# A change to a kernel

A Trainium2 kernel in raw Bass for eight cores. Each change is traced through the code before it is run; then its result is given, and at the end why.

## The inputs

From the reference program:

~~~python
D_MODEL = 1024
BATCH = 2
SEQ = 16384
DEPTH = 2
DEC_BATCH = 8
DEC_SEQ = 16
PAST_LEN = 1024
CHUNK = 64
WINDOW = 128
N_WIN_CHUNKS = WINDOW // CHUNK
HEAD_DIM = 64
N_Q_HEADS = 8
N_KV_HEADS = 2
GROUP = N_Q_HEADS // N_KV_HEADS
ATTN_WIDTH = N_Q_HEADS * HEAD_DIM
KV_WIDTH = N_KV_HEADS * HEAD_DIM
POOL_WINDOWS = (2, 4, 8, 16)
N_POOL_GROUPS = 4
POOL_WIDTH = 512
POOL_GROUP_DIM = POOL_WIDTH // N_POOL_GROUPS
POOL_MAXW = max(POOL_WINDOWS)
POOL_HIST = POOL_MAXW - 1
N_BRANCHES = 2
IN_WIDTH = ATTN_WIDTH + 2 * KV_WIDTH + POOL_WIDTH + N_BRANCHES * D_MODEL
D_FF = 2816
CONV_WIDTH = 3
CONV_HIST = CONV_WIDTH - 1
EPS = 1e-6
NEG_INF = -1e30
kernel_name = "hybrid_streaming_swa_pool_convffn_step"
def setup_inputs(seed: int = 0) -> dict:
    key = jax.random.key(seed)
    ks = jax.random.split(key, 24)
    def nrm(k, shape, scale):
        return jax.random.normal(k, shape, jnp.float32) * scale
    return {
        'x_prompt': nrm(ks[0], (BATCH, SEQ, D_MODEL), 1.0),
        'x_sample': nrm(ks[1], (DEC_BATCH, DEC_SEQ, D_MODEL), 1.0),
        'cache_k': nrm(ks[2], (DEPTH, DEC_BATCH, WINDOW, N_KV_HEADS, HEAD_DIM), 1.0),
        'cache_v': nrm(ks[3], (DEPTH, DEC_BATCH, WINDOW, N_KV_HEADS, HEAD_DIM), 1.0),
        'state_pool': nrm(ks[4], (DEPTH, DEC_BATCH, POOL_HIST, POOL_WIDTH), 1.0),
        'state_conv': nrm(ks[5], (DEPTH, DEC_BATCH, CONV_HIST, 2 * D_FF), 1.0),
        'norm_mix': 1.0 + nrm(ks[6], (DEPTH, D_MODEL), 0.05),
        'w_in': nrm(ks[7], (DEPTH, D_MODEL, IN_WIDTH), D_MODEL ** -0.5),
        'q_norm': 1.0 + nrm(ks[8], (DEPTH, HEAD_DIM), 0.05),
        'k_norm': 1.0 + nrm(ks[9], (DEPTH, HEAD_DIM), 0.05),
        'sinks': nrm(ks[10], (DEPTH, N_Q_HEADS), 1.0),
        'w_pool': nrm(ks[11], (DEPTH, N_POOL_GROUPS, POOL_GROUP_DIM, POOL_GROUP_DIM), POOL_GROUP_DIM ** -0.5),
        'pool_scale': 1.0 + nrm(ks[12], (DEPTH, POOL_WIDTH), 0.05),
        'w_br_attn': nrm(ks[13], (DEPTH, ATTN_WIDTH, D_MODEL), ATTN_WIDTH ** -0.5),
        'w_br_pool': nrm(ks[14], (DEPTH, POOL_WIDTH, D_MODEL), POOL_WIDTH ** -0.5),
        'gate_bias': nrm(ks[15], (DEPTH, N_BRANCHES, D_MODEL), 0.01),
        'w_out': nrm(ks[16], (DEPTH, D_MODEL, D_MODEL), D_MODEL ** -0.5),
        'norm_ffn': 1.0 + nrm(ks[17], (DEPTH, D_MODEL), 0.05),
        'w_up': nrm(ks[18], (DEPTH, D_MODEL, 2 * D_FF), D_MODEL ** -0.5),
        'conv_w': nrm(ks[19], (DEPTH, CONV_WIDTH, 2 * D_FF), CONV_WIDTH ** -0.5),
        'conv_b': nrm(ks[20], (DEPTH, 2 * D_FF), 0.01),
        'w_down': nrm(ks[21], (DEPTH, D_FF, D_MODEL), D_FF ** -0.5),
    }
~~~

## The kernel

This version passes the check below. Parts that the changes do not touch are left out, as marked.

~~~python
from contextlib import ExitStack
import numpy as np
import concourse.bass as bass
import concourse.mybir as mybir
from concourse.bass_utils import run_bass_kernel_spmd
F32 = mybir.dt.float32
BF16 = mybir.dt.bfloat16
ACTF = mybir.ActivationFunctionType
ALU = mybir.AluOpType
NCORES = 8
D = 1024
KT = 8
OWN = 4096
HALO = 384
TS = 16
TP = HALO + OWN
TT = TP + TS
EPS = 1e-6
DFF = 2816
NCH = 44
NJ = 22
PVL = 222
NXS = 4
NWS = 12
NFG = 9
FW = 480
# ... lines 27 to 33 stand in the diff
        self.out = None
        self.ins = ()
        self.kw = {}
    def _take(self, what, kw, *names):
        self.what, self.out, self.ins, self.kw = what, kw["out"], [kw[n] for n in names if n in kw], kw
    def matmul(self, **kw):
        self._take("matmul", kw, "lhsT", "rhs")
    def transpose(self, **kw):
        self._take("transpose", kw, "in_")
    def activation(self, **kw):
# ... lines 44 to 50 left out
    def tensor_copy(self, **kw):
        self._take("tensor_copy", kw, "in_")
# ... lines 53 to 56 left out
    def memset(self, out, value):
        self._take("memset", {"out": out})
def _free(ap):
    return int(np.prod(ap.shape[1:]))
TABLE_OF = {ACTF.Gelu: "gelu", ACTF.Tanh: "tanh", ACTF.Ln: "log", ACTF.Exp: "log"}
TO_PE, TO_OTHER, DRAIN, TABLE = 144, 100, 160, 1280
SWITCH, RUN_PV = 100, 580.0
DMA_START, DMA_END, DMA_RATE = 1400, 600, 280.0
def _estimate(op):
    p = _Probe()
    op.fn(p)
    n = _free(p.out)
# ... lines 69 to 75 stand in the diff
    if op.eng == "pe":
        if p.what == "transpose":
            return 56.0
        n = _free(p.ins[1])
        if p.ins[1].dtype == F32:
            return n * 4 / 2.4
        c = max(n / 2.4 + 2.5, 25.0)
        return c * 0.76 if p.ins[0].shape[0] == 64 and n >= 256 else c
    if op.eng == "act":
        op.table = TABLE_OF.get(p.kw["func"])
        return n * 0.835 + (260 if psum and "bias" in p.kw else 165)
    if op.eng == "dve":
        op.shared = len(p.ins) == 2 and not psum
        if p.what == "tensor_copy" and p.ins[0].dtype == BF16:
            return n * 0.5 + 160
        return n / 0.96 + 165
    op.shared = True
    return n * (2.2 if p.what == "tensor_tensor" else 1.0) + 100
class Sched:
    ENGS = ["pe", "act", "dve", "pool", "sp"]
    def __init__(self, nc, es, nsem=4):
        self.nc = nc
        self.es = es
        self.ops = []
# ... lines 100 to 102 left out
        for e in self.ENGS:
# ... lines 104 to 109 left out
    def region(self, res, lo, hi, phase):
        for other, (l2, h2, p2) in self.ranges.items():
            if p2 != phase and lo < h2 and l2 < hi:
                self.over.setdefault(res, []).append(other)
                self.over.setdefault(other, []).append(res)
        self.ranges[res] = (lo, hi, phase)
    def op(self, eng, fn, reads=(), writes=()):
        o = _Op()
        o.alias = tuple(dict.fromkeys(x for r in writes for x in self.over.get(r, ())))
        o.eng = eng; o.fn = fn; o.reads = tuple(reads); o.writes = tuple(writes)
        o.kind = "op"; o.stream = None; o.is_output = False
        o.waits = []; o.signal = False; o.sig = None; o.K = None; o.epoch = self.epoch
        o.gidx = len(self.ops)
        o.chain = None
        o.span = None
        o.half = False
        self.ops.append(o)
        return o
    def dma(self, eng, fn, reads=(), writes=(), stream=None, is_output=False, chain=None):
        o = self.op(eng, fn, reads, writes)
        o.chain = chain
        o.kind = "dma"
        o.stream = stream
        o.is_output = is_output
        if stream not in self.stream_sem:
            self.stream_sem[stream] = self.es.enter_context(self.nc.semaphore(f"dsem_{stream}"))
            self.stream_cnt[stream] = 0
        o.sidx = self.stream_cnt[stream]
        self.stream_cnt[stream] += 1
        if is_output:
            self.out_streams.add(stream)
        return o
    def _edges(self):
# ... lines 143 to 145 left out
        for op in self.ops:
            deps = {}
            for r in op.reads:
# ... lines 149 to 151 left out
                if r.startswith("ps"):
                    for rd in readers.get(r, ()):
                        if rd.eng != op.eng:
                            deps[rd] = True
            for wr in op.writes + op.alias:
                w = last_writer.get(wr)
                if w is not None:
                    deps[w] = True
                for rd in readers.get(wr, ()):
                    if rd is not op:
                        deps[rd] = True
            if op.kind == "dma":
                prev = stream_last.get(op.stream)
# ... lines 165 to 167 left out
                c = op.chain
                while c is not None:
                    deps.pop(c, None)
                    c = c.chain
            for r in op.reads:
                readers.setdefault(r, []).append(op)
            for wr in op.writes:
                last_writer[wr] = op
                readers[wr] = []
            op.preds = list(deps)
    def arrange(self):
        self._edges()
        since = {e: [] for e in self.ENGS}
        for op in self.ops:
            op.cost = _estimate(op)
            op.succ = []
            op.after = [] if op.chain is None else [op.chain]
            if op.kind == "dma" or op.eng == "sp":
                op.after += since[op.eng]
                since[op.eng] = [op]
            else:
# ... lines 189 to 200 stand in the diff
                if p.kind != "dma" and p.eng == "pe" and op.eng == "pe":
                    t = max(t, p.start + p.cost)
                else:
                    t = max(t, p.end + (TO_PE if op.eng == "pe" else TO_OTHER))
# ... lines 205 to 225 stand in the diff
            pend[e].remove(pick)
            op = pick[2]
            if op.table is not None and op.table != table:
                t += TABLE
                table = op.table
            if e == "pe" and op.half != halves:
                t += SWITCH
                halves = op.half
            op.start = t
            if op.shared:
# ... lines 236 to 249 stand in the diff
        readers = {}
        stream_last = {}
        eng_ops = {e: [] for e in self.ENGS}
        eng_K = {e: {} for e in self.ENGS}
        for op in self.ops:
            deps = {}
            for r in op.reads:
                w = last_writer.get(r)
                if w is not None:
                    deps[w] = "raw"
                if r.startswith("ps"):
                    for rd in readers.get(r, ()):
                        if rd.eng != op.eng and rd not in deps:
                            deps[rd] = "rar"
            for wr in op.writes:
                w = last_writer.get(wr)
                if w is not None and w not in deps:
                    deps[w] = "waw"
                for rd in readers.get(wr, ()):
                    if rd is not op and rd not in deps:
                        deps[rd] = "war"
            for al in op.alias:
                w = last_writer.get(al)
                if w is not None and w not in deps:
                    deps[w] = "waw"
                for rd in readers.get(al, ()):
                    if rd is not op and rd not in deps:
                        deps[rd] = "war"
            if op.kind == "dma":
                prev = stream_last.get(op.stream)
# ... lines 280 to 282 left out
                c = op.chain
                while c is not None:
                    deps.pop(c, None)
                    c = c.chain
            for r in op.reads:
# ... lines 288 to 321 left out
        for e in self.ENGS:
            for op in eng_ops[e]:
                if op.kind == "dma":
                    op.sig = (self.stream_sem[op.stream], 16 * (op.sidx + 1), 16)
                elif op.signal:
                    sem = self.eng_sems[e][op.epoch % self.nsem]
                    c = cnt.get(id(sem), 0) + 1
# ... lines 329 to 331 left out
    def emit(self):
# ... lines 333 to 335 left out
        def run(eh, name):
            for op in eng_ops[name]:
                for Dp in op.waits:
                    eh.wait_ge(Dp.sig[0], Dp.sig[1])
                ins = op.fn(eh)
                if op.sig is not None:
                    ins.then_inc(op.sig[0], op.sig[2])
# ... lines 343 to 345 left out
        with nc.Block() as block:
            @block.tensor
            def _(e):
                run(e, "pe")
            @block.scalar
            def _(e):
                run(e, "act")
            @block.vector
            def _(e):
                run(e, "dve")
            @block.gpsimd
            def _(e):
                run(e, "pool")
            @block.sync
            def _(e):
                run(e, "sp")
class Banks:
# ... lines 363 to 366 left out
        self.busy = set()
    def get(self):
        free = [b for b in range(self.n) if b not in self.busy]
        b = min(free, key=lambda x: self.rel[x])
        self.busy.add(b)
        return b
    def pair(self):
# ... lines 374 to 387 left out
UNITS = MIX_UNITS + FFN_UNITS
NU = len(UNITS)
UIDX = {n: i for i, (n, _) in enumerate(UNITS)}
def build_nc():
    nc = bass.Bass("TRN2", target_bir_lowering=False)
    def din(name, shape, dt=F32):
        return nc.dram_tensor(name, list(shape), dt, kind="ExternalInput").ap()
    def dout(name, shape, dt=F32):
        return nc.dram_tensor(name, list(shape), dt, kind="ExternalOutput").ap()
    xT = din("xT", [KT, 128, TT])
    x0p = din("x0p", [4, 128, 2, HALO + TS])
    wun = din("wun", [2 * NU, 128, 4096])
    wpt_d = din("wpt", [2, 128, 512])
    pvec = din("pvec", [128, 2 * PVL])
    expA_d = din("expA", [128, 8, 128])
    expB_d = din("expB", [128, 8, 128])
    invc_d = din("invc", [128, 4, 16])
    ident_d = din("ident", [128, 128])
    hv_d = din("hv", [128, 1])
    ckT_d = din("ckT", [2, 128, 128])
    cktm_d = din("cktm", [2, 128, 128])
    cv_d = din("cv", [2, 128, 2, 64])
    sph_d = din("sph", [2, 128, 4, 16])
# ... lines 411 to 422 left out
    x1 = nc.dram_tensor("x1", [KT, 128, TT], F32, kind="Internal").ap()
    wb = nc.dram_tensor("wb", [2 * NU, 128, 4096], BF16, kind="Internal").ap()
    es = ExitStack()
    with es:
        S = Sched(nc, es)
# ... lines 428 to 431 left out
        def alloc(name, shape, dt, phase="c"):
# ... lines 433 to 440 left out
        pv = sb("pv", [128, 2 * PVL], F32)
        hgb = sb("hgb", [128, 32], F32)
        esink = sb("esink", [128, 16], F32)
        epst = sb("epst", [128, 1], F32)
        hvt = sb("hvt", [128, 1], F32)
        invc = sb("invc_s", [128, 4, 16], F32)
# ... lines 447 to 449 left out
        hists = [sb(f"hists{l}", [128, NCH, 2], F32) for l in range(2)]
        xs = [sb(f"xsl{i}", [128, 2, 512], F32) for i in range(NXS)]
# ... lines 452 to 458 left out
        def su(phase, name, shape, dt, res=None):
# ... lines 460 to 466 left out
        wt = {}
        for n, sz in MIX_UNITS:
# ... lines 469 to 474 left out
        for n, sz in FFN_UNITS[:11]:
# ... lines 476 to 478 left out
        for n, sz in FFN_UNITS[11:]:
            wt[n] = su("f", "w_" + n, [128, sz], BF16)
        actT = su("f", "actT", [128, NJ, FW], BF16, [(f"actT{j}", j * FW * 2, (j + 1) * FW * 2) for j in range(NJ)])
        corr = su("f", "corr", [128, NCH, 2], F32)
        ctmp = su("f", "ctmp", [128, NCH], F32)
# ... lines 484 to 509 left out
        srt = [over(f"srt{i}", f"tg0{i}", 0, [128, 512], F32, "b", [(f"srt{i}", 0, 2048)]) for i in range(2)]
        sq = [over(f"sq{i}", f"tg1{i}", 0, [128, 512], BF16, "b", [(f"sq{i}", 0, 1024)]) for i in range(2)]
        expAB = [su("m", f"exp{i}", [128, 8, 128], F32) for i in range(2)]
        wpt = [su("m", f"wpt{l}", [128, 512], BF16) for l in range(2)]
        kcache = su("m", "kcache", [128, 128], BF16)
        Vcache = su("m", "Vcache", [128, 2, 66], BF16)
        sph = su("m", "sph", [128, 4, 16], F32)
        kg0 = su("m", "kg0", [128, HALO + TS], BF16)
        Vg0 = su("m", "Vg0", [128, 3, 2, 66], BF16, rows("Vg0_", 3, 264))
        Vsam = su("m", "Vsam", [128, 2, 66], BF16)
# ... lines 520 to 546 left out
        psb = es.enter_context(nc.psum_tensor("psb", [128, 8, 512], F32))
        def pr(*bs):
            return [f"ps{b}" for b in bs]
        def pvc(l, off, n=1):
            return pv[:, l * PVL + off: l * PVL + off + n]
        OFF_G = [0, 8]; OFF_GB = 16; OFF_PS = 32
        OFF_CW = [36, 80, 124]; OFF_CB = 168; OFF_GQ = 212; OFF_GK = 213; OFF_SK = 214
        def mm(out, lhsT, rhs, start, stop, reads, writes):
            S.op("pe", lambda e: e.matmul(out=out, lhsT=lhsT, rhs=rhs, start=start, stop=stop), reads=reads, writes=writes)
        def mm_run(mms, reads, writes, span, half=False):
            def run(e):
                for (out, lhsT, rhs, start, stop) in mms:
                    ins = e.matmul(out=out, lhsT=lhsT, rhs=rhs, start=start, stop=stop)
                return ins
            o = S.op("pe", run, reads=reads, writes=writes)
            o.span, o.half = span, half
        def act(out, in_, func, reads, writes, **kw):
            S.op("act", lambda e: e.activation(out=out, in_=in_, func=func, **kw), reads=reads, writes=writes)
        def tt(eng, out, a, b, op, reads, writes):
            S.op(eng, lambda e: e.tensor_tensor(out=out, in0=a, in1=b, op=op), reads=reads, writes=writes)
        def stt(out, a, s, b, op0, op1, reads, writes):
            S.op("dve", lambda e: e.scalar_tensor_tensor(out=out, in0=a, scalar=s, in1=b, op0=op0, op1=op1),
                 reads=reads, writes=writes)
        def copy(eng, out, in_, reads, writes):
            S.op(eng, lambda e: e.tensor_copy(out=out, in_=in_), reads=reads, writes=writes)
        def dma(out, in_, reads, writes, stream, is_output=False, eng="sp", chain=None):
            return S.dma(eng, lambda e: e.dma_start(out=out, in_=in_), reads=reads, writes=writes, stream=stream,
                         is_output=is_output, chain=chain)
        wseq = {"n": 0}
        def wres(n):
            return [f"w_brp{g}" for g in range(4)] if n == "brp" else ["w_" + n]
        def load_first(n, after=()):
            i = UIDX[n]
            sz = UNITS[i][1]
            st = f"wf{wseq['n'] % NWS}"
            wseq["n"] += 1
            h = sz // 2
            c = dma(wt[n][:, 0:h], wun[i, :, 0:h], list(after), wres(n), st, eng="pool")
            dma(wt[n][:, h:sz], wun[i, :, h:sz], [], wres(n), st, eng="pool", chain=c)
        def load_w(l, *ns):
            for n in ns:
                i = l * NU + UIDX[n]
                sz = UNITS[UIDX[n]][1]
                st = f"w{wseq['n'] % NWS}"
                wseq["n"] += 1
                dma(wt[n][:, 0:sz], wb[i, :, 0:sz], [f"wb{i}"], wres(n), st, eng="act")
        castq = [(0, n) for n, _ in FFN_UNITS] + [(1, n) for n, _ in UNITS]
        def cast_next():
            if castq:
                l, n = castq.pop(0)
                i = l * NU + UIDX[n]
# ... lines 598 to 610 stand in the diff
        def res_none(pair, t, n):
            return []
        chunks = {"xm0": [], "xm1": [], "x1": []}
        def res_of(nm):
            def f(pair, t, n):
                out = []
                for (lo, hi, tag) in chunks[nm]:
                    if t < hi and lo < t + n:
                        out.append(f"{nm}_{tag}_{pair}")
                assert out
                return out
            return f
        class NormJob:
            def __init__(self, src, src_res, segs, dst, dres, l, ni, zero=None, lead0=0, keep=None):
                self.keep = keep
                self.src, self.src_res, self.segs, self.dst, self.dres = src, src_res, segs, dst, dres
                self.l, self.ni, self.zero, self.lead0 = l, ni, zero, lead0
# ... lines 628 to 634 stand in the diff
                    if packed is not None:
                        src = packed[p, :, :, A:B]
# ... lines 637 to 645 stand in the diff
                    k = 2 * p + h
                    if self.keep is not None:
                        X, xr, b = self.keep[0][:, k, A:B], f"{self.keep[1]}{p}", k % 3
                    else:
                        i = self.slot[p]
                        X, xr, b = xs[i][:, h, A:B], f"xs{i}", 0 if k == 0 else 1 + k % 2
                    if self.keep is not None and self.keep[2] is not None and h == 1:
                        tt("dve", sqx[b][:, A:B], X, X, ALU.mult, [xr], [f"sqx{b}"])
                    else:
                        act(sqx[b][:, A:B], X, ACTF.Square, [xr], [f"sqx{b}"])
                    if self.keep is None:
                        if k > 0:
                            tt("pool", sqx[0][:, A:B], sqx[0][:, A:B], sqx[b][:, A:B], ALU.add, ["sqx0", f"sqx{b}"], ["sqx0"])
                        continue
                    if k == 0:
                        self.bk = PB.get()
                    mm(psb[:, self.bk, A:B], onesf[:, :], sqx[b][:, A:B], k == 0, k == KT - 1, ["onesf", f"sqx{b}"], pr(self.bk))
            def stat_end(self):
                if self.keep is not None:
                    return
                A, B = self.A, self.B
                copy("pool", nhl[:, 0, A:B], sqx[0][:, A:B], ["sqx0"], ["nh"])
                tt("pool", nhl[:, 1, A:B], sqx[0][:, A:B], nhl[:, 0, A:B], ALU.subtract, ["sqx0", "nh"], ["nl"])
            def root(self):
                A, B = self.A, self.B
                if self.keep is not None:
                    bk = self.bk
                else:
                    bk = PB.get()
                    mm(psb[:, bk, A:B], ones[:, :], nhl[:, 0, A:B], True, False, ["nh", "ones"], pr(bk))
                    mm(psb[:, bk, A:B], ones[:, :], nhl[:, 1, A:B], False, True, ["nl", "ones"], pr(bk))
                self.bk = bk
                act(psb[:, bk, A:B], psb[:, bk, A:B], ACTF.Ln, pr(bk) + ["epst"], pr(bk), bias=epst[:, 0:1], scale=1.0)
                act(psb[:, bk, A:B], psb[:, bk, A:B], ACTF.Exp, pr(bk), pr(bk), scale=-0.5)
            def scale(self, p):
                A, B = self.A, self.B
                if self.keep is not None:
                    X, o, xr = self.keep[0], 2 * p, f"{self.keep[1]}{p}"
                else:
                    i = self.slot[p]
                    X, o, xr = xs[i], 0, f"xs{i}"
                if p == 0 and self.lead0:
                    S.op("dve", lambda e: e.memset(self.dst[:, :, 0:self.lead0], 0.0), writes=[f"{self.dres}_{k}" for k in range(KT)])
# ... lines 689 to 695 stand in the diff
                for p in range(4):
                    self.load(p)
            def scales(self):
                for p in range(4):
                    self.scale(p)
        class MG:
            pass
        def homes(g):
            b = g.par
            g.off = 0
# ... lines 706 to 708 left out
            g.eD = (dT[b], [f"dT{b}_{j}" for j in range(4)])
            g.eM = (mixT, "mixT")
            g.q = (qT, [f"qT{j}" for j in range(4)])
        def mixer_groups(l):
# ... lines 713 to 725 left out
            g.kv = (kg0, "kg0", Vg0, "Vg0_")
# ... lines 727 to 729 left out
            for t in range(1, nt):
                q0 = max(g.C0 - t * 128, 0)
                g.att.append(dict(col=t * 128 + q0, n=128 - q0, q0=q0, nkc=128,
                                  kp=(kg0[:, (t - 1) * 128:t * 128], "kg0"), vp=(Vg0[:, t - 1], f"Vg0_{t - 1}"),
# ... lines 734 to 748 left out
            for i in range(1, OWN // 512 + 1):
# ... lines 750 to 755 left out
                g.kv = (kT[b], f"kT{b}", Vw[b], f"Vw{b}_")
# ... lines 757 to 759 left out
                for t in range(4):
                    if t > 0:
                        kp, vp = (kT[b][:, (t - 1) * 128:t * 128], f"kT{b}"), (Vw[b][:, t - 1], f"Vw{b}_{t - 1}")
                    elif i == 1:
                        kp, vp = (kg0[:, (nt - 1) * 128:nt * 128], "kg0"), (Vg0[:, nt - 1], f"Vg0_{nt - 1}")
                    else:
                        kp, vp = (kT[1 - b][:, 384:512], f"kT{1 - b}"), (Vw[1 - b][:, 3], f"Vw{1 - b}_3")
                    g.att.append(dict(col=t * 128, n=128, q0=0, nkc=128, kp=kp, vp=vp,
                                      kc=(kT[b][:, t * 128:(t + 1) * 128], f"kT{b}"), vc=(Vw[b][:, t], f"Vw{b}_{t}")))
# ... lines 769 to 773 left out
        qkst = {"n": 0, "pend": None}
        def qk_flush():
            if qkst["pend"] is None:
                return
            l, bk, a, b_, gain_off, dests, s = qkst["pend"]
            qkst["pend"] = None
            bk2 = PB.get()
            mm(psb[:, bk2, a:b_], bones[:, :], sq[s][:, a:b_], True, True, [f"sq{s}", "bones"], pr(bk2))
            act(srt[s][:, a:b_], psb[:, bk2, a:b_], ACTF.Ln, pr(bk2) + ["epst"], [f"srt{s}"], bias=epst[:, 0:1], scale=1.0)
            PB.put(bk2)
# ... lines 784 to 790 stand in the diff
            X, xr = G.X
            for k in range(KT):
                mm(psb[:, bk, a:G.N], w[:, k, c * 128:(c + 1) * 128], X[:, k, a:G.N], k == 0, k == KT - 1, [wr, f"{xr}_{k}"], pr(bk))
            qk_flush()
            s = qkst["n"] % 2
            qkst["n"] += 1
            act(sq[s][:, a:G.N], psb[:, bk, a:G.N], ACTF.Square, pr(bk), [f"sq{s}"])
            qkst["pend"] = (l, bk, a, G.N, gain_off, dests, s)
        def wv(n, k):
            sz = dict(UNITS)[n]
            return wt[n][:, 0:sz].rearrange("p (k c) -> p k c", k=k)
# ... lines 802 to 810 left out
        def b_values(l, G, lo=0, hi=9):
            X, xr = G.X
            vb, vr = G.kv[2:4]
            vt = [(c, 128, vb[:, t, :, 0:64], f"{vr}{t}", t) for t, c in enumerate(G.tiles)]
            if G.samp is not None:
                vt.append((G.samp, TS, Vsam[0:TS, :, 0:64], "Vsam", None))
            for (c, n, dst, rn, t) in vt[lo:hi]:
                v_tile(X, xr, c, n, dst, rn, vs_o[l, 128 - TS:128, :] if t is None else vo_o[l] if G.last and t == 3 else None)
        def b_pool(l, G, j):
            X, xr = G.X
            wp = wv("pin", 8)
            P0 = 0 if G.own else G.C0 - 16
            bk = PB.get()
            for k in range(KT):
                mm(psb[:, bk, P0:G.N], wp[:, k, j * 128:(j + 1) * 128], X[:, k, P0:G.N], k == 0, k == KT - 1, ["w_pin", f"{xr}_{k}"], pr(bk))
# ... lines 826 to 881 left out
        def v_tile(X, xr, c, n, dst, rn, o):
# ... lines 883 to 886 left out
            src = psb[0:n, bk, 0:128]
# ... lines 888 to 892 left out
        def stage_B_small(l, G):
            X, xr = G.X
# ... lines 895 to 903 left out
            src = psb[:, bk, 0:4 * npi].rearrange("p (j c) -> p j c", j=4)
# ... lines 905 to 938 left out
            v_tile(X, xr, G.samp, TS, Vsam[0:TS, :, 0:64], "Vsam", vs_o[l, 128 - TS:128, :])
            qk_flush()
            copy("dve", xnS[:, :, :], X[:, :, C0:N], [f"{xr}_{k}" for k in range(KT)], [f"xnS_{k}" for k in range(KT)])
        def window(G, j, r, n, col, bk, b0):
# ... lines 943 to 954 left out
            c0 = 0
            flat = G.i < 3 and G.samp is None
            if G.own and G.i == 1:
                tt("dve", cur[:, 16:32], cur[:, 16:32], invc[:, j, :], ALU.mult, [cr, "invc"], [cr])
                tt("dve", G.eD[0][:, j, col:col + 16], cur[:, 16:32], pinb[r][:, 16:32], ALU.subtract, [cr, f"pinb{r}"], [dr])
                c0 = 16
# ... lines 961 to 1003 left out
        def att_T(l, G, a):
# ... lines 1005 to 1007 left out
            for j in range(4):
                S.op("pe", lambda e, j=j: e.transpose(out=pT[:, j, 0:n], in_=atok[ab][0:n, j * 128:(j + 1) * 128], identity=ident[0:n, 0:n]),
                     reads=[f"atok{ab}", "ident"], writes=pr(bk))
            copy("dve", G.eA[0][:, :, col - G.off:col - G.off + n], pT[:, 0:4, 0:n], pr(bk), G.eA[1])
            PB.put(bk)
        def att_steps(l, *Gs):
            A = [(G, a) for G in Gs for a in G.att]
            steps = []
            for i in range(len(A) + 2):
                st = []
# ... lines 1018 to 1025 left out
        def att_spread(l, G):
            A = G.att
# ... lines 1028 to 1034 left out
        def stage_E(l, G, m):
            C0, N = G.C0, G.N
            X, xr = G.eX
# ... lines 1038 to 1044 left out
            src = [G.eA, G.eD]
# ... lines 1046 to 1065 left out
        def out_mm(w, wr, c, src, sres, ks, K, bk, C0, N, O=0):
            for k in ks:
                mm(psb[:, bk, C0:N], w(k)[:, c * 128:(c + 1) * 128], src[:, k, C0 - O:N - O], k == 0, k == K - 1, [wr(k), f"{sres}{k}"], pr(bk))
        def stage_F(l, G):
            C0, N = G.C0, G.N
            src, sr = (xT, res_none) if l == 0 else (x1, res_of("x1"))
# ... lines 1072 to 1077 left out
            for h in range(2):
# ... lines 1079 to 1084 left out
                for c in range(4):
# ... lines 1086 to 1097 left out
                    stt(xs[i][:, hh, C0:N], psb[:, bks[c], C0:N], 0.5, xs[i][:, hh, C0:N], ALU.mult, ALU.add,
                        pr(bks[c]) + [f"xs{i}"], [f"xs{i}"])
                    PB.put(bks[c])
                    if hh == 1:
                        d = None
                        for (a, b, t) in G.rsegs:
                            d = dma(xm[l][2 * p:2 * p + 2, :, t:t + b - a].rearrange("k p t -> p k t"), xs[i][:, :, a:b],
                                [f"xs{i}"], [f"xm{l}_{G.i}_{p}"], f"xs{i}", True, chain=d)
            for (a, b, t) in G.rsegs:
                chunks[f"xm{l}"].append((t, t + b - a, f"{G.i}"))
        def ffn_groups(l):
            first = 192 if l == 0 else HALO
            total = TP - first + TS + 2
            n = -(-total // NFG)
# ... lines 1112 to 1114 left out
            for i in range(NFG):
# ... lines 1116 to 1121 left out
                g.NN = g.n + (TS + 2 if g.samp else 0)
                g.NP = g.NN + 2
                g.nsegs = [(0, g.n + 2, t - 2)]
                g.osegs = [(0, g.n, t)]
                if g.samp:
                    g.nsegs.append((g.n + 4, g.n + 4 + TS, TP))
                    g.osegs.append((g.n + 2, g.n + 2 + TS, TP))
                g.zero = (g.n + 2, g.n + 4) if g.samp else None
                t += g.n
                gs.append(g)
            assert t == TP
            return gs
        def ffn_norm(l, g):
            return NormJob(xm[l], res_of(f"xm{l}"), g.nsegs, xn0, "xn0", l, 1, zero=g.zero)
# ... lines 1136 to 1145 stand in the diff
            def flush():
                for (j, u) in pend:
                    act(ug[u][:, 0:NN], ug[u][:, 0:NN], ACTF.Gelu, [f"ug{u}"], [f"ug{u}"])
                    tt("dve" if j >= NJ - 2 else "pool", actT[:, j, 0:NN], ug[u][:, 0:NN], uv[u][:, 0:NN], ALU.mult,
                       [f"ug{u}", f"uv{u}"], [f"actT{j}"])
                pend.clear()
            for j in range(NJ):
                f, pi = j // 2, j % 2
                w = wv(f"up{f}", 8)
                u = j % 3
                for half, (c, ub, ur) in enumerate(((j, ug[u], f"ug{u}"), (NJ + j, uv[u], f"uv{u}"))):
                    bk = PB.get()
# ... lines 1158 to 1164 stand in the diff
                    if g.samp:
# ... lines 1166 to 1172 stand in the diff
                    if half == 1:
                        flush()
                pend.append((j, u))
                mid(j)
            flush()
            if g.last:
                dma(co_o[l], hpo[:, :, :], ["hpo"], [], "misc_out", True)
            if g.samp:
                dma(cs_o[l], hso[:, :, :], ["hso"], [], "misc_out", True)
        def ffn_down(l, g, before_batch, extra=None):
            NN = g.NN
            slots = {}
            out, onm = (x1, "x1") if l == 0 else (yT_o, None)
            def rload(p):
                slots[p] = xload(xm[l], res_of(f"xm{l}"), p, g.osegs)
            w = lambda k: wt[f"dn{k // 4}"][:, (k % 4) * 1024:(k % 4 + 1) * 1024]
            wr = lambda k: f"w_dn{k // 4}"
            for h in range(2):
                bks = [PB.get() for _ in range(4)]
                parts = (range(0, 16), range(16, NJ)) if h == 0 else (range(0, NJ),)
                for pi_, ks in enumerate(parts):
                    for c in range(4):
                        m = h * 4 + c
                        out_mm(w, wr, m, actT, "actT", ks, NJ, bks[c], 0, NN)
                        if h == 0 and pi_ == 0 and c == 0:
                            before_batch()
                            if extra is not None:
                                extra.loads()
# ... lines 1201 to 1246 left out
        def mix_norm(l, G, keep=None):
            src, sr = (xT, res_none) if l == 0 else (x1, res_of("x1"))
            return NormJob(src, sr, G.nsegs, G.X[0], G.X[1], l, 0, lead0=G.lead0, keep=keep)
        def fold_pool(l, g):
            br = wv("brp", 4)
            bks = [PB.get(), PB.get()]
            for h in range(2):
                mm(psb[:, bks[h], :], wpt[l][:, g * 128:(g + 1) * 128], br[:, g, h * 512:(h + 1) * 512], True, True,
                   [f"wpt{l}", f"w_brp{g}"], pr(bks[h]))
            act(br[:, g, 0:512], psb[:, bks[0], :], ACTF.Copy, pr(bks[0]), [f"w_brp{g}"])
            copy("dve", br[:, g, 512:1024], psb[:, bks[1], :], pr(bks[1]), [f"w_brp{g}"])
            PB.put(*bks)
        def v_ones():
            for b in range(2):
                S.op("pool", lambda e, b=b: e.memset(Vw[b][:, :, :, 64:66], 1.0), writes=[f"Vw{b}_{t}" for t in range(4)])
        nj0 = mix_norm(0, mg[0][0], keep=(xst0, "xst0_", x0p))
        nj1 = mix_norm(0, mg[0][1], keep=(xst1, "xst1_", None))
        wraw = [(atok32[:, :], "atok32"), (atok32[:, :], "atok32")]
        def tables(l, after=()):
            if l == 1:
                dma(sph[:], sph_d[l], [], ["sph"], "c5")
            dma(expAB[0][:], expA_d, list(after), ["exp0"], "c2")
            dma(expAB[1][:], expB_d, [], ["exp1"], "c3")
            dma(wraw[l][0], wpt_d[l], [], [wraw[l][1]], "c8")
            dma(kcache[:], ckT_d[l], [], ["kcache"], "c6", eng="pool")
            S.op("pool", lambda e: e.memset(Vcache[:], 1.0), writes=["Vcache"])
            dma(Vcache[:, :, 0:64], cv_d[l], [], ["Vcache"], "c7", eng="pool")
            S.op("pool", lambda e: e.memset(Vsam[:, :, 64:66], 1.0), writes=["Vsam"])
            v_ones()
            S.op("pool", lambda e: e.tensor_copy(out=Vg0[:, :, :, 64:66].rearrange("p t g e -> p (t g) e"),
                                                 in_=hvt[:, 0:1].unsqueeze(1).to_broadcast([128, 6, 2])),
                 reads=["hvt"], writes=[f"Vg0_{t}" for t in range(3)])
        def pool_map(l):
# ... lines 1280 to 1306 stand in the diff
        nj0.scales()
        b_keys(0, G0)
        b_values(0, G0)
        copy("dve", pS0[:, :, 0:16], sph[:, :, :], ["sph"], ["pS0"])
        for j in range(4):
# ... lines 1312 to 1318 stand in the diff
        ast["eng"] = "pool"
        b_keys(0, G1)
# ... lines 1321 to 1329 stand in the diff
        steps0 = att_steps(0, G0, G1)
        for j in range(4):
            b_pool(0, G1, 3 - j)
            b_query(0, G1, j)
            nj2.stat(j)
            if j > 0:
                for st in steps0.pop(0):
                    st()
        nj2.stat_end()
        b_stores(0, G0)
        for l in range(2):
            dma(hists[l][:], scT_d[l], [], [f"hists{l}"], "c5")
        for l in range(2):
            dma(vs_o[l, 0:128 - TS, :], cv_d[l, TS:128].rearrange("s g d -> s (g d)"), [], [], "misc_out", True)
            dma(kcp_o[l], cktm_d[l, TS:128, :], [], [], "misc_out", True)
        FFN_AFTER = {0: ["up2"], 1: ["up3"], 2: ["up4"], 3: ["up5"]}
        MIX_AFTER = {i: [n] for i, (n, _) in enumerate(MIX_UNITS)}
# ... lines 1347 to 1349 left out
        for l in range(2):
            S.epoch += 1
            gs, fs = mg[l], fg[l]
            if l == 0:
                nj2.root()
                nj2.scales()
                stage_B(0, G2, steps0[0:5])
                load_first("out1")
                for g in range(4):
                    fold_pool(0, g)
                for st in steps0[5]:
                    st()
                assert len(steps0) == 6
                i0 = 0
            else:
                tables(1)
# ... lines 1366 to 1420 left out
            for i, g in enumerate(fs):
                S.epoch += 1
                end = g.last and l == 0
# ... lines 1424 to 1528 left out
def kernel(x_prompt, x_sample, cache_k, cache_v, state_pool, state_conv,
# ... lines 1530 to 1533 left out
    wun = _pack_units(f(w_in), f(w_br_attn), f(w_br_pool), f(w_out), f(w_up), f(w_down))
    wpt = np.ascontiguousarray(f(w_pool).transpose(0, 3, 1, 2)).reshape(2, 128, 512)
    pvt = _pack_vec(f(norm_mix), f(norm_ffn), f(gate_bias), f(pool_scale), f(conv_w), f(conv_b), f(q_norm), f(k_norm), f(sinks))
    expA, expB, ident, inv_any, inv_first = _const_tables()
    B = x_prompt.shape[0]
    in_maps = []
    for c in range(NCORES):
# ... lines 1541 to 1547 left out
        sph = np.zeros((2, 128, 4, 16), np.float32)
# ... lines 1549 to 1590 left out
~~~

## The check

Each version is built for the chip and then run in the instruction-level simulator with its race detector on. The run must end, and the outputs must be finite and agree with the reference within bounds. A version can fail by a data race, a semaphore race, a deadlock, NaN or inf, wrong values, a read of memory that it has not written, or a refusal by the build. The simulator fills memory that was never written with NaN and refuses most reads of bytes that still belong to an earlier tile.

## Change 1, to the kernel above

~~~diff
--- before.py
+++ after.py
@@ -27,7 +27,7 @@
 class _Op:
     __slots__ = ("eng", "fn", "reads", "writes", "kind", "stream", "is_output", "eidx", "sidx",
                  "waits", "signal", "sig", "K", "epoch", "gidx", "chain", "alias",
-                 "preds", "after", "succ", "left", "cost", "table", "size", "shared", "start", "end", "span", "half")
+                 "preds", "after", "succ", "left", "cost", "table", "size", "shared", "start", "end", "span", "half", "then")
 class _Probe:
     def __init__(self):
         self.what = None
@@ -69,7 +69,7 @@
     op.table, op.size, op.shared = None, 0, False
     psum = any(r[0:2] == "ps" and r[2:].isdigit() for r in op.reads)
     if op.kind == "dma":
-        op.size = max(int(np.prod(x.shape)) * (4 if x.dtype == F32 else 2) for x in (p.out, p.ins[0]))
+        op.size = max([int(np.prod(x.shape)) * (4 if x.dtype == F32 else 2) for x in (p.out, p.ins[0])] + [65536])
         return 600.0 if op.eng == "pool" else 50.0
     if op.span is not None:
         return op.span
@@ -189,12 +189,18 @@
                 since[op.eng].append(op)
         for op in self.ops:
             op.left = len(op.preds) + len(op.after)
-            for p in op.preds + op.after:
+            op.then = []
+        for op in self.ops:
+            for p in op.preds:
                 p.succ.append(op)
+            for p in op.after:
+                p.then.append(op)
         free = {e: 0.0 for e in self.ENGS}
         pend = {e: [] for e in self.ENGS}
-        table, busy, halves = None, {}, False
+        table, halves = None, False
         lock = {"dve": 0.0, "pool": 0.0}
+        queues = {}
+        now = 0.0
         def released(op):
             t = 0.0
             for p in op.preds:
@@ -205,21 +211,43 @@
             for p in op.after:
                 t = max(t, p.start + p.cost)
             pend[op.eng].append((t, op.gidx, op))
-        def serve(queue, t, size):
-            t = max(t + DMA_START, busy.get(queue, 0.0))
-            ends = sorted(u for q, u in busy.items() if q != queue and u > t)
-            left = float(size)
-            while ends and t + left * (1 + len(ends)) / DMA_RATE > ends[0]:
-                left -= (ends[0] - t) * DMA_RATE / (1 + len(ends))
-                t = ends.pop(0)
-            busy[queue] = t + left * (1 + len(ends)) / DMA_RATE
-            return busy[queue] + DMA_END
+        def done(ops):
+            for q in ops:
+                q.left -= 1
+                if q.left == 0:
+                    released(q)
+        def moved(limit):
+            nonlocal now
+            while True:
+                live = [q for q in queues.values() if q and q[0][0] <= now]
+                later = min((q[0][0] for q in queues.values() if q and q[0][0] > now), default=None)
+                total = sum(q[0][3] for q in live)
+                step = min((q[0][1] * total / (DMA_RATE * q[0][3]) for q in live), default=None)
+                if step is None and later is None:
+                    return None
+                until = now + step if step is not None and (later is None or now + step <= later) else later
+                if until + DMA_END > limit:
+                    return None
+                for q in live:
+                    q[0][1] -= (until - now) * DMA_RATE * q[0][3] / total
+                now = until
+                for q in live:
+                    if q[0][1] <= 1e-6:
+                        op = q.pop(0)[2]
+                        op.end = now + DMA_END
+                        if q:
+                            q[0][0] = max(q[0][0], now)
+                        return op
         for op in self.ops:
             if op.left == 0:
                 released(op)
         order = []
-        while len(order) < len(self.ops):
-            t, e = min((max(free[e], min(x[0] for x in pend[e])), i) for i, e in enumerate(self.ENGS) if pend[e])
+        while len(order) < len(self.ops) or any(queues.values()):
+            t, e = min(((max(free[e], min(x[0] for x in pend[e])), i) for i, e in enumerate(self.ENGS) if pend[e]), default=(1e12, 0))
+            op = moved(t)
+            if op is not None:
+                done(op.succ)
+                continue
             e = self.ENGS[e]
             half = e == "pe" and halves
             pick = min((x for x in pend[e] if x[0] <= t), key=lambda x: (half and not x[2].half, x[1]))
@@ -236,14 +264,13 @@
                 t = max(t, lock["pool" if e == "dve" else "dve"])
                 lock[e] = t + op.cost
             free[e] = t + op.cost
-            op.end = t + op.cost + (DRAIN if e == "pe" else 0)
+            order.append(op)
             if op.kind == "dma":
-                op.end = serve(e, free[e], op.size)
-            order.append(op)
-            for q in op.succ:
-                q.left -= 1
-                if q.left == 0:
-                    released(q)
+                queues.setdefault(e, []).append([free[e] + DMA_START, float(op.size), op, 2.0 if e == "pool" else 1.0])
+            else:
+                op.end = t + op.cost + (DRAIN if e == "pe" else 0)
+                done(op.succ)
+            done(op.then)
         self.ops = sorted(order, key=lambda o: (o.start, o.gidx))
     def _analyze(self):
         last_writer = {}
@@ -598,13 +625,13 @@
                 sz = UNITS[UIDX[n]][1]
                 dma(wb[i, :, 0:sz], wun[i, :, 0:sz], [], [f"wb{i}"], f"cast{len(castq) % 4}", eng="pool")
         xst = {"n": 0}
-        def xload(src, src_res, pair, segs, zero=None):
+        def xload(src, src_res, pair, segs, zero=None, eng="sp"):
             i = xst["n"] % NXS
             xst["n"] += 1
             c = None
             for (a, b, t) in segs:
                 c = dma(xs[i][:, :, a:b], src[2 * pair:2 * pair + 2, :, t:t + b - a].rearrange("k p t -> p k t"),
-                        src_res(pair, t, b - a), [f"xs{i}"], f"xs{i}", chain=c)
+                        src_res(pair, t, b - a), [f"xs{i}"], f"xs{i}", chain=c, eng=eng)
             if zero is not None:
                 S.op("pool", lambda e: e.memset(xs[i][:, :, zero[0]:zero[1]], 0.0), writes=[f"xs{i}"])
             return i
@@ -628,7 +655,7 @@
                 self.A = min(s[0] for s in segs)
                 self.B = max(s[1] for s in segs)
                 self.slot = {}
-            def load(self, p, after=()):
+            def load(self, p, after=(), eng="sp"):
                 if self.keep is not None:
                     t, nm, packed = self.keep
                     A, B = self.A, self.B
@@ -637,9 +664,9 @@
                     else:
                         (a, b, c), = self.segs
                         src = self.src[2 * p:2 * p + 2, :, c:c + b - a].rearrange("k p t -> p k t")
-                    dma(t[:, 2 * p:2 * p + 2, A:B], src, list(after), [f"{nm}{p}"], f"{nm}{p}")
+                    dma(t[:, 2 * p:2 * p + 2, A:B], src, list(after), [f"{nm}{p}"], f"{nm}{p}", eng=eng)
                     return
-                self.slot[p] = xload(self.src, self.src_res, p, self.segs, self.zero)
+                self.slot[p] = xload(self.src, self.src_res, p, self.segs, self.zero, eng)
             def stat(self, p):
                 A, B = self.A, self.B
                 for h in range(2):
@@ -689,7 +716,7 @@
                 for h in range(2):
                     k = 2 * p + h
                     stt(self.dst[:, k, A:B], X[:, o + h, A:B], pvc(self.l, OFF_G[self.ni] + k, 1), psb[:, self.bk, A:B], ALU.mult, ALU.mult,
-                        [xr, "pv"] + pr(self.bk), [f"{self.dres}_{k}"])
+                        [xr, f"pv{self.l}"] + pr(self.bk), [f"{self.dres}_{k}"])
                 if p == 3:
                     PB.put(self.bk)
             def loads(self):
@@ -784,7 +811,7 @@
             act(srt[s][:, a:b_], srt[s][:, a:b_], ACTF.Exp, [f"srt{s}"], [f"srt{s}"], scale=-0.5)
             for (lo, hi, dst, rn) in dests:
                 stt(dst, psb[:, bk, lo:hi], pvc(l, gain_off, 1), srt[s][:, lo:hi], ALU.mult, ALU.mult,
-                    pr(bk) + [f"srt{s}", "pv"], [rn])
+                    pr(bk) + [f"srt{s}", f"pv{l}"], [rn])
             PB.put(bk)
         def qk_job(l, G, w, wr, c, a, gain_off, dests):
             bk = PB.get()
@@ -1136,10 +1163,10 @@
         def ffn_corr(l):
             cw0, cw1 = pvc(l, OFF_CW[0], NCH), pvc(l, OFF_CW[1], NCH)
             hs = hists[l]
-            tt("pool", corr[:, :, 0], hs[:, :, 0], cw0, ALU.mult, [f"hists{l}", "pv"], ["corr"])
-            tt("pool", ctmp[:, :], hs[:, :, 1], cw1, ALU.mult, [f"hists{l}", "pv"], ["ctmp"])
+            tt("pool", corr[:, :, 0], hs[:, :, 0], cw0, ALU.mult, [f"hists{l}", f"pv{l}"], ["corr"])
+            tt("pool", ctmp[:, :], hs[:, :, 1], cw1, ALU.mult, [f"hists{l}", f"pv{l}"], ["ctmp"])
             tt("pool", corr[:, :, 0], corr[:, :, 0], ctmp[:, :], ALU.add, ["corr", "ctmp"], ["corr"])
-            tt("pool", corr[:, :, 1], hs[:, :, 1], cw0, ALU.mult, [f"hists{l}", "pv"], ["corr"])
+            tt("pool", corr[:, :, 1], hs[:, :, 1], cw0, ALU.mult, [f"hists{l}", f"pv{l}"], ["corr"])
         def ffn_up(l, g, mid):
             NN, NP = g.NN, g.NP
             pend = []
@@ -1158,7 +1185,7 @@
                     for k in range(KT):
                         mm(psb[:, bk, 0:NP], w[:, k, half * 256 + pi * 128:half * 256 + (pi + 1) * 128], xn0[:, k, 0:NP],
                            k == 0, k == KT - 1, [f"w_up{f}", f"xn0_{k}"], pr(bk))
-                    act(ub[:, 0:NN], psb[:, bk, 2:NP], ACTF.Identity, pr(bk) + ["pv"], [ur],
+                    act(ub[:, 0:NN], psb[:, bk, 2:NP], ACTF.Identity, pr(bk) + [f"pv{l}"], [ur],
                         bias=pvc(l, OFF_CB + c, 1), scale=pvc(l, OFF_CW[2] + c, 1))
                     if g.last:
                         act(hpo[:, c, :], psb[:, bk, g.n:g.n + 2], ACTF.Copy, pr(bk), ["hpo"])
@@ -1166,7 +1193,7 @@
                         act(hso[:, c, :], psb[:, bk, NP - 2:NP], ACTF.Copy, pr(bk), ["hso"])
                     for tap, sh in ((1, 1), (0, 0)):
                         stt(ub[:, 0:NN], psb[:, bk, sh:sh + NN], pvc(l, OFF_CW[tap] + c, 1), ub[:, 0:NN], ALU.mult, ALU.add,
-                            pr(bk) + [ur, "pv"], [ur])
+                            pr(bk) + [ur, f"pv{l}"], [ur])
                     if g.samp:
                         tt("pool", ub[:, g.n + 2:g.n + 4], ub[:, g.n + 2:g.n + 4], corr[:, c, :], ALU.add, [ur, "corr"], [ur])
                     PB.put(bk)
@@ -1280,27 +1307,53 @@
             for g in range(4):
                 S.op("dve", lambda e, l=l, g=g: e.tensor_scalar(out=wpt[l][:, g * 128:(g + 1) * 128], in0=wraw[l][0][:, g * 128:(g + 1) * 128],
                                                                 scalar1=pvc(l, OFF_PS + g, 1), scalar2=None, op0=ALU.mult),
-                     reads=[wraw[l][1], "pv"], writes=[f"wpt{l}"])
+                     reads=[wraw[l][1], f"pv{l}"], writes=[f"wpt{l}"])
         G0, G1, G2 = mg[0][0:3]
         nj2 = mix_norm(0, G2)
         ast["eng"] = "dve"
-        nj0.loads()
-        dma(pv[:], pvec, [], ["pv"], "c0")
-        nj1.loads()
-        dma(hvt[:], hv_d, [], ["hvt"], "c1")
-        dma(invc[:], invc_d, [], ["invc"], "c4")
-        dma(sph[:], sph_d[0], [], ["sph"], "c5")
+        nj0.load(0, eng="sp")
+        nj0.load(2, eng="sp")
+        dma(hvt[:], hv_d, [], ["hvt"], "c1", eng="sp")
+        dma(pv[:, 0:PVL], pvec[:, 0:PVL], [], ["pv0"], "c0", eng="sp")
+        nj1.load(0, eng="sp")
+        nj1.load(2, eng="sp")
+        dma(invc[:], invc_d, [], ["invc"], "c4", eng="sp")
+        dma(sph[:], sph_d[0], [], ["sph"], "c5", eng="sp")
+        dma(wraw[0][0], wpt_d[0], [], [wraw[0][1]], "c8", eng="sp")
+        dma(pv[:, PVL:], pvec[:, PVL:], [], ["pv1"], "c0", eng="sp")
+        dma(expAB[0][:], expA_d, [], ["exp0"], "c2", eng="sp")
+        dma(expAB[1][:], expB_d, [], ["exp1"], "c3", eng="sp")
+        nj2.load(2, eng="sp")
+        nj2.load(3, eng="sp")
+        nj0.load(1, eng="act")
+        nj0.load(3, eng="act")
+        nj1.load(1, eng="act")
+        nj1.load(3, eng="act")
+        nj2.load(1, eng="act")
+        nj2.load(0, eng="act")
         for (t, r, v) in ((onesf, "onesf", 1.0 / D), (epst, "epst", EPS), (ones, "ones", 1.0 / D), (bones, "bones", 0.0)):
             S.op("dve", lambda e, t=t, v=v: e.memset(t[:], v), writes=[r])
         for h in range(2):
             S.op("dve", lambda e, h=h: e.memset(bones[h * 64:(h + 1) * 64, h * 64:(h + 1) * 64], 1.0 / 64), writes=["bones"])
+        S.op("pool", lambda e: e.memset(Vcache[:], 1.0), writes=["Vcache"])
         load_first("kv")
         load_first("pin")
-        load_first("q")
+        load_first("q", ["xst1_3"])
         dma(ident[:], ident_d, [], ["ident"], "c_ident", eng="pool")
-        tables(0, ["w_pin"])
-        for n in ("brp", "bra", "eg0", "eg1", "eg2", "eg3", "out0"):
-            load_first(n)
+        dma(kcache[:], ckT_d[0], [], ["kcache"], "c6", eng="pool")
+        dma(Vcache[:, :, 0:64], cv_d[0], [], ["Vcache"], "c7", eng="pool")
+        load_first("brp")
+        load_first("eg0", ["xs3"])
+        load_first("bra")
+        load_first("eg1")
+        load_first("eg3")
+        load_first("out0")
+        load_first("eg2")
+        S.op("pool", lambda e: e.memset(Vsam[:, :, 64:66], 1.0), writes=["Vsam"])
+        v_ones()
+        S.op("pool", lambda e: e.tensor_copy(out=Vg0[:, :, :, 64:66].rearrange("p t g e -> p (t g) e"),
+                                             in_=hvt[:, 0:1].unsqueeze(1).to_broadcast([128, 6, 2])),
+             reads=["hvt"], writes=[f"Vg0_{t}" for t in range(3)])
         for p in range(4):
             nj0.stat(p)
         nj0.root()
@@ -1312,7 +1365,6 @@
             b_pool(0, G0, 3 - j)
         for p in range(4):
             nj1.stat(p)
-        nj2.loads()
         copy("dve", xE[:, :, :], xn0[:, :, G0.C0:G0.N], [f"xn0_{k}" for k in range(KT)], [f"xE_{k}" for k in range(KT)])
         nj1.root()
         nj1.scales()
@@ -1321,9 +1373,9 @@
         b_pool_sample(G0)
         b_values(0, G1)
         for l in range(2):
-            act(esink[:, l * 8:(l + 1) * 8], pvc(l, OFF_SK, 8), ACTF.Exp, ["pv"], ["esink"])
+            act(esink[:, l * 8:(l + 1) * 8], pvc(l, OFF_SK, 8), ACTF.Exp, [f"pv{l}"], ["esink"])
             S.op("dve", lambda e, l=l: e.tensor_scalar(out=hgb[:, l * 16:(l + 1) * 16], in0=pvc(l, OFF_GB, 16), scalar1=0.5, scalar2=None,
-                                                       op0=ALU.mult), reads=["pv"], writes=["hgb"])
+                                                       op0=ALU.mult), reads=[f"pv{l}"], writes=["hgb"])
         pool_map(0)
         for j in range(4):
             b_query(0, G0, j)
~~~

### Trace

1. The hunks in diff order.
   - `_Op` gains the slot `then`.
   - `_estimate` puts a floor of 65536 on DMA size.
   - `arrange` splits `succ` from `then`, drops `busy`, and adds `queues` and `now`.
   - `serve` gives way to `done` and `moved`, and the main loop is rewritten.
   - `xload` and `NormJob.load` take `eng`.
   - Readers of `"pv"` become `pv0`/`pv1` in scale, qk, corr, up, pool_map, esink and hgb.
   - The startup DMAs move over sp, act and pool. `tables(0, ...)` is unrolled, the weight order changes, and `nj2.loads()` moves to the front.

2. Do the counts in `arrange` still reach zero? `op.left = len(op.preds) + len(op.after)`. Each entry of `preds` puts the op in one `succ`, and each entry of `after` puts it in one `then`. If a chained DMA has its chain op both in `[op.chain]` and in `since`, `after` holds it twice, `then` holds it twice, and both are decremented. `op.then = []` runs in its own loop before any append, so no list is wiped. The counts balance.

3. Is the sorted order still topological? This decides correctness, because `_analyze` derives its waits from the sorted `self.ops`. For a DMA predecessor, `done(op.succ)` runs only after `moved` has set `op.end = now + DMA_END`, and `released` then takes at least `p.end + 100`. So the successor's start is later. For a compute predecessor, `op.end` is set on the line before `done(op.succ)`. PE to PE uses `p.start + p.cost`, with a positive cost. For `then`, `p.start` and `p.cost` are set before `done(op.then)`, which gives at least 50 for a DMA. Every dependency edge keeps its direction in the sort key `(o.start, o.gidx)`.

4. Can the loop stall or crash? First trip: `queues` is empty, `moved` finds no `live` and no `later`, returns None, and an op is picked. Middle trip: an sp DMA issued with `free` at 50 enters as `[1450, size, op, 1.0]`. Indices 0 to 3 are read as start, bytes, op and weight, which matches. A limit below `until + 600` returns without changing state. Last trip: every op is in `order` but queues remain, so the default limit 1e12 applies, `moved` jumps to `later`, drains and returns ops until `any(queues.values())` is false. With nothing pending and DMAs in flight, the same default serves and their successors are released.

   Could rounding leave a residue above 1e-6 for ever? With `now` near 4e6 ns the spacing of doubles is under 1e-9, and times 280 bytes per ns that is under 3e-7. A larger residue would give a step that still advances `now`. The loop ends.

5. pv: who writes which bytes? `pv[:, 0:PVL]` is written as `pv0`, `pv[:, PVL:]` as `pv1`. `pvc(l, off, n)` gives `l * PVL + off`. The highest offset is `OFF_SK` 214 with 8 columns, ending at 222 = PVL, so layer 0 never enters `pv1`. Each printed reader names `pv{l}` with the l that it passes to `pvc`, and `self.l` in `scale` matches `self.l`. The esink and hgb loops use their own l, and both DMAs stand before them. hgb and esink keep their own names for later readers.

6. Both pv DMAs use stream `c0`. Could a wait for 16 be met by the second one's partial increments? The Trainium skill's DMA page warns of two transfers in flight on one semaphore. `_analyze` fetches `prev = stream_last.get(op.stream)` for each DMA; the lines that use it are left out. The passing code already puts two hists loads with different resources on `c5` under that treatment, and here too both are on sp. No printed line opens a race.

7. Slots of nj2: `load(2)`, `load(3)`, `load(1)`, `load(0)` take i = 0, 1, 2, 3. So slot = {2:0, 3:1, 1:2, 0:3}. `stat` and `scale` look up `self.slot[p]`, so p = 0 reads `xs3`, as written. The next `xload` has n = 4 and takes xs0; its write waits for nj2's readers of xs0. Stream `xs2` is first used from act and later from sp; the later write depends on the readers of `xs2`, which follow the completion of the act DMA. Ordered.

8. Do early xs loads overwrite live bytes? They formerly stood after nj1's stats and before `nj1.scales()`, so xst1 was already live beside them. xst0 is newly live beside them. `xs` is allocated by a plain `sb` of [128, 2, 512] rather than by `over`. The placement of xst0 is in left-out lines, so an overlap cannot be shown. The printed `xs` allocation gives no sharing.

9. expA, expB, wraw and sph now precede `nj0.load(1)`, `nj0.load(3)` and `nj1.load(1)`. Could one overwrite another? In the old order all were written before `nj0.stat(0)` and read after it, so they were simultaneously live and must be disjoint. The new order among them is harmless.

10. The unrolled tables: exp0, exp1, atok32, kcache, the Vcache memset then its DMA on 0:64, the Vsam ones, `v_ones`, and Vg0 from hvt are all present. The memset of Vcache comes first in program order, and both write `"Vcache"`, giving a WAW edge. hvt is written by `c1` before the Vg0 copy. `tables(1)` remains for layer 1.

11. Weights: the first loads are kv, pin, q, brp, eg0, bra, eg1, eg3, out0, eg2, then out1: n = 0 to 10, distinct `wf` streams under NWS = 12. All ten original names are there. `["xst1_3"]` and `["xs3"]` name resources written earlier in program order by `nj1.load(3)` and `nj2.load(0)` on act. Those act DMAs need nothing from pool, so the pool waits close no cycle. A later writer of xs3 merely gets a WAR edge on eg0's first half.

12. Engine legality: loads moved to act are fp32 to fp32 with no cast, which the skill's DMA page allows on the scalar queue. Casting loads (weights, kcache, ident, Vcache) stay on pool. No buffer or stream name is added, so SBUF and the semaphore count do not grow.

13. Forecast: the riskiest new access is the early write of xs0 to xs3 while xst0 is live. The separate `sb` allocation and the slot lookup close it on the printed lines. The rest is a reorder whose edges are re-derived by `_analyze`. A pass is expected, with residual doubt in the unseen placement of xst0 and the stream lines.

Verdict before the run: it passes the check (chance of passing: 88 in 100).

### Result

The version failed with a semaphore race.

~~~text
SemaphoreRace: SP (I-35102) waits for semaphore $146 dsem_wf4 >= 16, which can be met by Pool (I-32343) (incremented it to 16) and also by Pool (I-32344) (incremented it to 32): on hardware the wait may pass after either.
~~~

## Trying a fix

The message says SP's wait for `dsem_wf4 >= 16` can be met by either of two Pool increments. Counting `load_first` calls from kv as 0, eg0 is 4. The change's `load_first("eg0", ["xs3"])` makes only eg0's first half a reader of xs3. A later SP load into xs3 therefore waits for that half, `16 * (0 + 1)`. The second half is chained: its edge to the first is popped, so nothing orders its increments, and both halves can fill the 16 together. `load_first("q", ["xst1_3"])` may leave the same half-count open to later writers over xst1. A repair must hold these loads without making a chained half a reader. Pool memsets reading xst1_3 and xs3, placed before q and eg0, signal on a compute semaphore instead.

~~~diff
--- before.py
+++ after.py
@@ -1336,13 +1336,14 @@
         for h in range(2):
             S.op("dve", lambda e, h=h: e.memset(bones[h * 64:(h + 1) * 64, h * 64:(h + 1) * 64], 1.0 / 64), writes=["bones"])
-        S.op("pool", lambda e: e.memset(Vcache[:], 1.0), writes=["Vcache"])
         load_first("kv")
         load_first("pin")
-        load_first("q", ["xst1_3"])
+        S.op("pool", lambda e: e.memset(Vcache[:], 1.0), reads=["xst1_3"], writes=["Vcache"])
+        load_first("q")
         dma(ident[:], ident_d, [], ["ident"], "c_ident", eng="pool")
         dma(kcache[:], ckT_d[0], [], ["kcache"], "c6", eng="pool")
         dma(Vcache[:, :, 0:64], cv_d[0], [], ["Vcache"], "c7", eng="pool")
         load_first("brp")
-        load_first("eg0", ["xs3"])
+        S.op("pool", lambda e: e.memset(Vsam[:, :, 64:66], 1.0), reads=["xs3"], writes=["Vsam"])
+        load_first("eg0")
         load_first("bra")
         load_first("eg1")
@@ -1350,5 +1351,4 @@
         load_first("out0")
         load_first("eg2")
-        S.op("pool", lambda e: e.memset(Vsam[:, :, 64:66], 1.0), writes=["Vsam"])
         v_ones()
         S.op("pool", lambda e: e.tensor_copy(out=Vg0[:, :, :, 64:66].rearrange("p t g e -> p (t g) e"),
~~~

Later writers of xs3 or over xst1 now depend on a Pool memset, not on half of a chained load. `since` puts each Pool DMA after the earlier Pool computes, so q and eg0 stay behind their gates. The awaited Act loads need nothing from Pool, so no cycle closes, and no tile or semaphore is added. The remaining risk is a second race that the first hid, for example on `c0`, whose ordering rests on left-out lines. Chance of passing: 85 in 100.

The patched version passed the check.

The pass, not run on a chip, confirms that the reported race is gone. The patch cures it: writers of `xs3` no longer wait on the first half of `eg0`. The "must" of the try is too strict: a chained half may be the reader if each half has its own semaphore, because the other half then cannot meet the wait for 16. That xst1 left "the same half-count open" rests on left-out lines; the q hunk was not tested alone. The `Vcache` and `Vsam` memsets now wait for loads whose data they do not use. `load_first` still passes `after` to one half, so another caller could repeat the slip.

## Why change 1 failed

A wait for a count races with an increment that it did not count when that increment can help to meet it in place of a counted one and is ordered neither after the wait nor after the counted ones. The message shows the case. Before the change each printed `load_first` call left `after` empty. Harm on a chip is unlikely (not run): neither half touches the bytes of `xs3`, an ordering token only, and weight readers depend on the last writer, the second half.

The trace in hindsight. Step 11 went wrong. It reached the place and wrote "A later writer of xs3 merely gets a WAR edge on eg0's first half", then stopped. It assumed that an extra edge only adds a harmless wait, and never computed the wait's value. Step 6 asked exactly this question of `c0`, but it was not asked of `wf4`.

"Distinct `wf` streams under NWS = 12" rules out mixing between units, not within one. Step 13 then named the early `xs` writes as the riskiest access, which was the wrong place. The patched version keeps both gates but moves them to Pool computes, so the resource's reader no longer signals on a `wf` stream.

To carry over. When a resource is added to the reads of a DMA that shares its semaphore with a later one, find the resource's next writer and compute the wait value: the later DMA's increments can help to meet that wait, unless they are counted in it or ordered after the wait or after the counted increments.
